# A change to a kernel

A Trainium2 kernel in raw Bass. Each change is traced through the code before it is run; then its result is given, and at the end why.

## The inputs

From the reference program:

~~~python
D_MODEL = 1024
BATCH = 1
SEQ = 512
DEPTH = 2
CHUNK = 64
N_META = 16
D_FF = 2816
N_BRANCH = 3
BRANCH_W = 512
RW_HEADS = 8
RW_HEAD = 64
RW_LORA_W = 64
RW_LORA_A = 64
RW_LORA_G = 128
RW_COLS = 3 * BRANCH_W + RW_LORA_W + RW_LORA_A + RW_LORA_G
RW_GN_EPS = 64e-5
ML_HEADS = 4
ML_HEAD = 128
ML_CONV = 4
ML_CHUNK = 64
ML_COLS = 4 * BRANCH_W + 2 * ML_HEADS
DSA_HEADS = 8
DSA_HEAD = 64
DSA_LATENT = 128
IDX_HEADS = 8
IDX_HEAD = 64
TOPK_MAX = 256
QBLOCK = 128
DSA_COLS = BRANCH_W + DSA_LATENT + IDX_HEADS * IDX_HEAD + IDX_HEAD + IDX_HEADS
GATE_COLS = N_BRANCH * D_MODEL
N_IN = RW_COLS + ML_COLS + DSA_COLS + GATE_COLS
NORM_EPS = 1e-6
kernel_name = "hybrid_rwkv7_mlstm_dsa_macaron_encoder"
_drawn_inputs = setup_inputs
def setup_inputs(seed: int = 0) -> dict:
    key = jax.random.key(seed)
    ks = iter(jax.random.split(key, 32))
    f32 = jnp.float32
    def nrm(shape, scale):
        return jax.random.normal(next(ks), shape, f32) * scale
    return {
        "x": nrm((BATCH, SEQ, D_MODEL), 1.0),
        "meta_tokens": nrm((N_META, D_MODEL), 1.0),
        "norm_gain": 1.0 + nrm((DEPTH, 6, D_MODEL), 0.02),
        "ffn_w_in": nrm((DEPTH, 2, D_MODEL, 2 * D_FF), D_MODEL ** -0.5),
        "ffn_w_out": nrm((DEPTH, 2, D_FF, D_MODEL), D_FF ** -0.5),
        "w_in": nrm((DEPTH, D_MODEL, N_IN), D_MODEL ** -0.5),
        "rw_mu": jax.random.uniform(next(ks), (DEPTH, RW_COLS), f32),
        "rw_w0": jnp.linspace(-6.5, -1.5, BRANCH_W, dtype=f32) + nrm((DEPTH, BRANCH_W), 0.1),
        "rw_w_up": nrm((DEPTH, RW_LORA_W, BRANCH_W), RW_LORA_W ** -0.5),
        "rw_a0": nrm((DEPTH, BRANCH_W), 0.1),
        "rw_a_up": nrm((DEPTH, RW_LORA_A, BRANCH_W), RW_LORA_A ** -0.5),
        "rw_g_up": nrm((DEPTH, RW_LORA_G, BRANCH_W), RW_LORA_G ** -0.5),
        "rw_k_k": 0.85 + nrm((DEPTH, BRANCH_W), 0.02),
        "rw_k_a": 1.0 + nrm((DEPTH, BRANCH_W), 0.02),
        "rw_r_k": nrm((DEPTH, RW_HEADS, RW_HEAD), 0.1),
        "rw_gn_gain": 1.0 + nrm((DEPTH, BRANCH_W), 0.02),
        "rw_gn_bias": nrm((DEPTH, BRANCH_W), 0.02),
        "ml_conv_w": nrm((DEPTH, ML_CONV, 2 * BRANCH_W), ML_CONV ** -0.5),
        "ml_conv_b": nrm((DEPTH, 2 * BRANCH_W), 0.02),
        "ml_i_bias": nrm((DEPTH, ML_HEADS), 0.1),
        "ml_f_bias": jnp.linspace(3.0, 6.0, ML_HEADS, dtype=f32) + nrm((DEPTH, ML_HEADS), 0.1),
        "ml_norm_gain": 1.0 + nrm((DEPTH, BRANCH_W), 0.02),
        "dsa_kv_norm": 1.0 + nrm((DEPTH, DSA_LATENT), 0.02),
        "dsa_w_uk": nrm((DEPTH, DSA_HEADS, DSA_HEAD, DSA_LATENT), DSA_HEAD ** -0.5),
        "dsa_w_uv": nrm((DEPTH, DSA_HEADS, DSA_LATENT, DSA_HEAD), DSA_LATENT ** -0.5),
        "w_branch": nrm((DEPTH, N_BRANCH, BRANCH_W, D_MODEL), BRANCH_W ** -0.5),
        "w_out": nrm((DEPTH, D_MODEL, D_MODEL), D_MODEL ** -0.5),
    }
def setup_inputs(seed=0):
    import zlib
    import numpy as np
    out = dict(_drawn_inputs(seed))
    spreads = {}
    factors = {'rw_k_k': 3.073,
     'rw_gn_gain': 2.938,
     'ml_conv_b': 2.812,
     'ml_i_bias': 64.0,
     'ml_norm_gain': 2.836,
     'dsa_kv_norm': 3.766}
    for name, (base, spread) in spreads.items():
        noise = np.random.default_rng([zlib.crc32(name.encode()), seed]).standard_normal(out[name].shape)
        drawn = base * np.exp(spread * noise) if base else spread * noise
        out[name] = __import__('jax').numpy.asarray(drawn.astype(out[name].dtype))
    for name, factor in factors.items():
        out[name] = (out[name] * factor).astype(out[name].dtype)
    return out
~~~

## The kernel

This version passes the check below. Parts that the changes do not touch are left out, as marked.

~~~python
import math
from contextlib import ExitStack
import numpy as np
import concourse.bass as bass
from concourse import mybir
F32 = mybir.dt.float32
F32R = mybir.dt.float32r
ALU = mybir.AluOpType
ACT = mybir.ActivationFunctionType
AX = mybir.AxisListType.X
ds = bass.ds
P = 128
D_MODEL, SEQ, N_META, DEPTH, D_FF = 1024, 512, 16, 2, 2816
T = SEQ + N_META
# ... lines 15 to 22 left out
C_GATE = C_KIDX + 64 + 8
N_IN = C_GATE + 3 * D_MODEL
EPS = 1e-6
# ... lines 26 to 31 stand in the diff
DECAY = -math.exp(-0.5)
G_NORM, G_CONVW, G_CONVB, G_MU, G_W0, G_A0, G_KK, G_KA, G_RK, G_GG, G_GB, G_MLN, G_KVN = (
    0, 48, 80, 88, 102, 106, 110, 114, 118, 122, 126, 130, 134)
G_END = 135
T_R, T_K, T_V, T_WA, T_G = 0, 4, 8, 12, 13
# ... lines 37 to 41 left out
class Chain:
# ... lines 43 to 48 left out
    def enter(self, i, per):
        self.start, self.per = self.n, per
        self.base = i * per
    def leave(self, count):
        assert self.n - self.start == self.per, (self.n - self.start, self.per)
        self.n = self.start + count * self.per
        self.base = 0
def build_program(nc, x, meta_tokens, norm_gain, ffn_w_in, ffn_w_out, w_in, rw_mu, rw_w0, rw_w_up,
# ... lines 57 to 60 left out
    with ctx:
# ... lines 62 to 66 left out
        def S(name):
            if name not in named:
                named[name] = sem(name)
            return named[name]
        def sb(stack, name, shape, dt=F32):
            names[name] = names.get(name, 0) + 1
            return stack.enter_context(nc.sbuf_tensor(f"{name}_{names[name]}", shape, dt))
        PS = ctx.enter_context(nc.psum_tensor("PS", [P, 8, 512], F32))
# ... lines 75 to 83 left out
        eye2 = sb(ctx, "eye2", [P, 64])
# ... lines 85 to 102 left out
        def high_part(act, n, land, W, WH, w, k):
# ... lines 104 to 106 left out
            nc.scalar.activation(WH[:, w, 0:k], W[:, w, 0:k], ACT.Copy).then_inc(S("high"), 1)
        def low_part(g, n, W, WH, WL, w, k):
            g.wait_ge(S("high"), n + 1)
            g.sem_inc(S("pool_passed"), 1)
# ... lines 111 to 115 left out
                def _(sp):
                    numbers = [s.num for s in sems]
                    assert numbers == list(range(numbers[0], numbers[0] + len(numbers)))
                    sp.sem_clear(range(numbers[0], numbers[-1] + 1))
# ... lines 120 to 142 left out
                def _(sp):
                    sp.dma_start(xt[0:N_META, 0, :], meta_tokens).then_inc(loaded, 16)
                    for j in range(4):
                        sp.dma_start(xt[:, 1 + j, :], x[0, j * P:(j + 1) * P, :]).then_inc(loaded, 16)
# ... lines 147 to 191 left out
                def _(v):
                    for f in range(KD):
                        v.wait_ge(ev["pe_to_dve"], f + 1)
                        b = 2 * (f % 4)
                        nc.vector.tensor_copy(h[:, f, 0:400], PS[:, b, 0:400])
                        nc.vector.tensor_copy(h[:, f, 400:T], PS[:, b + 1, 0:T - 400]).then_inc(ev["dve_to_pe"], 1)
        def phase_params(st, l):
            pa = sb(st, "pa", [P, P])
            pb = sb(st, "pb", [P, P])
            def rows(src, n):
# ... lines 202 to 225 left out
                def _(pe):
                    pe.wait_ge(loaded, 13 * 16)
                    nc.tensor.transpose(PS[:, 0, 0:G_MU], pa[0:G_MU, :], ident[0:G_MU, 0:G_MU])
                    n = G_END - G_MU
                    nc.tensor.transpose(PS[:, 0, G_MU:G_END], pb[0:n, :], ident[0:n, 0:n]
                                        ).then_inc(ev["pe_to_dve"], 1)
                @block.vector
                def _(v):
                    v.wait_ge(ev["pe_to_dve"], 1)
                    nc.vector.tensor_copy(prm[:], PS[:, 0, 0:G_END]).then_inc(dve_own, 1)
        class Norms:
# ... lines 237 to 243 left out
            def scalar(self, act):
# ... lines 245 to 254 left out
                if self.pre is not None:
                    for k in range(KD):
                        act.wait_ge(S("normed"), k + 1)
                        nc.scalar.activation(uh[:, k], self.ring[k % 4], ACT.Copy).then_inc(S("u_high"), 1)
# ... lines 259 to 354 left out
                def _(act):
                    norms.scalar(act)
                @block.tensor
                def _(pe):
                    norms.tensor(pe)
                @block.vector
                def _(v):
                    norms.vector(v)
                @block.gpsimd
                def _(g):
                    norms.gpsimd(g)
        def phase_ffn_in(hh, hl, l, which, post, pre):
            with ExitStack() as st:
                W, WH, WL = weight_buffers(st, KD)
                sg = sb(st, "sg", [P, 2, T])
# ... lines 370 to 384 left out
                    def _(g):
                        norms.gpsimd(g)
                        with g.Fori(0, NI) as i:
                            for s in range(4):
                                low_part(g, 4 * i + s, W, WH, WL, s % 2, KD)
# ... lines 390 to 453 left out
                    def _(g):
                        with g.Fori(0, NI) as i:
                            for s in range(4):
                                low_part(g, 4 * i + s, W, WH, WL, s % 2, KH)
                    @block.scalar
                    def _(act):
                        with act.Fori(0, NI) as i:
                            for s in range(4):
                                high_part(act, 4 * i + s, 32 * i + 16 * (s // 2) + 16, W, WH, s % 2, KH)
# ... lines 463 to 487 left out
        def phase_proj(pj, tok, w, xh, xl, l, c0, n, small_too, post=None, pre=None):
            with ExitStack() as st:
# ... lines 490 to 497 left out
                with nc.Block() as block:
                    @block.sync
                    def _(sp):
                        sp.sem_inc(S("split"), 2)
                        with sp.Fori(0, NI) as i:
                            for s in range(2):
# ... lines 504 to 506 left out
                                sp.dma_start(W[:, s, 0:KD], wv[:, :, ds(c, P)]).then_inc(landed[s], 16)
# ... lines 508 to 539 left out
                    def _(pe):
# ... lines 541 to 558 left out
                        if small_too:
                            tile(n, w_small, lambda t, k: flatw(t, w_small)[:, k, 0:P])
                            for j, (t0, m) in enumerate(QT):
                                for k in range(KD):
                                    sm = lambda t: flatw(t, w_small)[:, k, P:P + 16]
                                    tk = lambda t: t[:, k, t0:t0 + P]
# ... lines 565 to 588 left out
        def phase_merge(y_of, mh, ml, l, st):
# ... lines 590 to 596 left out
            with nc.Block() as block:
                @block.sync
                def _(sp):
                    sp.sem_inc(S("split"), 2)
                    sp.sem_inc(S("projected"), 2)
                    with sp.Fori(0, NI) as i:
                        for s in range(6):
# ... lines 604 to 606 left out
                            sp.dma_start(W[:, s % 2], wv[:, :, ds(c, P)]).then_inc(landed[s % 2], 16)
                            if s % 3 == 0:
# ... lines 609 to 611 left out
                                sp.dma_start(WB[:, s // 3], wb[:, :, ds(c, P)]).then_inc(landed[2 + s // 3], 16)
                @block.gpsimd
                def _(g):
                    with g.Fori(0, NI) as i:
                        for s in range(6):
                            low_part(g, 6 * i + s, W, WH, WL, s % 2, KD)
# ... lines 618 to 660 left out
                def _(v):
                    with v.Fori(0, NI) as i:
                        for m in range(2):
# ... lines 664 to 673 left out
                            nc.vector.tensor_tensor(acc[:, 0], acc[:, 0], acc[:, 1], ALU.add).then_inc(dve_own, 1)
# ... lines 675 to 685 left out
        def phase_end(st):
            ot = sb(st, "ot", [P, 4, D_MODEL])
            with nc.Block() as block:
# ... lines 689 to 701 left out
                def _(v):
                    for n in range(8):
                        v.wait_ge(ev["pe_to_dve"], n + 1)
                        nc.vector.tensor_copy(ot[:, n // 2, (n % 2) * 512:(n % 2) * 512 + 512], PS[:, n % 4, :]
                                              ).then_inc(ev["dve_to_pe"], 1)
                @block.sync
                def _(sp):
                    for j in range(4):
                        sp.wait_ge(ev["dve_to_pe"], 2 * j + 2)
                        sp.dma_start(out[0, j * P:(j + 1) * P, :], ot[:, j, :]).then_inc(stored, 16)
                    sp.wait_ge(stored, 64)
        def phase_rwkv(pj, tok, y_of, l, st):
            s1, s2, s3 = (sb(st, f"rw_s{i}", [P, 4, T]) for i in range(3))
            gup = sb(st, "gup", [P, BW])
            rq = sb(st, "rw_rq", [P, 8 * len(ST_)])
            early = st.enter_context(ExitStack())
            s4 = sb(early, "rw_s3", [P, 4, T])
            lora = sb(early, "lora", [P, BW])
            th = sb(early, "th", [P, T])
            omka = sb(early, "omka", [P, 4])
            wide = sb(early, "wide", [P, 4, len(ST_), P])
            def widen(wide, name):
                for m in range(4):
                    nc.vector.tensor_copy(
                        wide[:, m].rearrange("p j (b n) -> p j b n", b=2),
                        rq[:].rearrange("p (j c) -> p j c", c=8)[:, :, 2 * m:2 * m + 2].unsqueeze(3)
                        .broadcast_to([P, len(ST_), 2, 64])).then_inc(S(name), 1)
            per_parity = half_ones[:].rearrange("p (a b) -> p a b", b=64)[:, :, 0]
            r_, k_, v_ = pj[:, T_R:T_R + 4], pj[:, T_K:T_K + 4], pj[:, T_V:T_V + 4]
            yb, a_, kh = y_of
            fl = lambda t: t.rearrange("p a n -> p (a n)")
            col = lambda c, m: prm[:, c + m:c + m + 1]
            bank2 = lambda m: PS[:, 2 * m:2 * m + 2, 0:H2]
            with nc.Block() as block:
                @block.sync
                def _(sp):
                    for dst, src in ((lora[0:64], rw_w_up), (lora[64:P], rw_a_up), (gup[:], rw_g_up)):
                        sp.dma_start(dst, src[ds(l, 1)].rearrange("a k n -> (a k) n")).then_inc(loaded, 16)
                @block.vector
                def _(v):
                    own = Chain(v, dve_own)
                    for t0, n in ((T_WA, 2), (T_R, 4), (T_K, 4), (T_V, 4)):
                        p = pj[:, t0:t0 + n]
                        own(nc.vector.tensor_tensor(s1[:, 0:n, 1:T], p[:, :, 0:T - 1], p[:, :, 1:T], ALU.subtract))
                        own(nc.vector.tensor_scalar(s1[:, 0:n, 0:1], p[:, :, 0:1], -1.0, None, ALU.mult))
                        for m in range(n):
                            own(nc.vector.scalar_tensor_tensor(
                                out=pj[:, t0 + m], in0=s1[:, m], scalar=col(G_MU, t0 + m), in1=pj[:, t0 + m],
# ... lines 750 to 755 stand in the diff
                        own(nc.vector.tensor_scalar(kh[:, m], k_[:, m], col(G_KK, m), None, ALU.mult))
                    v.sem_inc(S("kappa"), 1)
                    v.wait_ge(S("sigmoid_w"), 4)
                    own(nc.vector.tensor_scalar(s1[:], s1[:], DECAY, None, ALU.mult))
# ... lines 760 to 769 left out
                    for m in range(4):
                        v.wait_ge(S("kappa_spread"), m + 1)
                        own(nc.vector.tensor_tensor(kh[:, m], kh[:, m], spread(m), ALU.mult))
                    own(nc.vector.tensor_scalar(omka[:], prm[:, G_KA:G_KA + 4], -1.0, 1.0, ALU.mult, ALU.add))
                    v.wait_ge(S("sigmoid_a"), 4)
                    for m in range(4):
# ... lines 776 to 782 stand in the diff
                    act.wait_ge(S("inner_mixed"), 1)
                    nc.scalar.activation(th[64:P], pj[64:P, T_WA], ACT.Copy)
# ... lines 785 to 791 left out
                    for m in range(4):
                        act.wait_ge(S("lora_a"), m + 1)
                        nc.scalar.activation(halves(a_[:, m]), bank2(m), ACT.Sigmoid, bias=col(G_A0, m)
                                             ).then_inc(S("sigmoid_a"), 1)
                    nc.scalar.activation(s4[:], kh, ACT.Square).then_inc(S("kappa_squares"), 1)
                    act.wait_ge(S("logs"), 1)
# ... lines 798 to 804 stand in the diff
                def _(pe):
                    pe.wait_ge(loaded, 48)
                    pe.wait_ge(S("th"), 1)
                    for b, name in ((0, "lora_w"), (64, "lora_a")):
# ... lines 809 to 817 left out
                    token_sums(lambda m: s4[:, m], per_parity, 2).then_inc(S("kappa_sums"), 1)
                    for m in range(4):
                        pe.wait_ge(S("kappa_wide"), m + 1)
                        token_spread(lambda j: wide[:, m, j], m).then_inc(S("kappa_spread"), 1)
# ... lines 822 to 885 stand in the diff
                           flat(causal[:]).unsqueeze(1).broadcast_to([P, GC, 320]), ALU.mult
# ... lines 887 to 893 stand in the diff
                        v.sem_inc(S("powers"), 1)
                        v.wait_ge(S("squared"), 3 * g + 2)
# ... lines 896 to 905 stand in the diff
                        nc.vector.tensor_copy(n8[:], nps[:, :, 0])
                        own(tt(za[:], zps, zb[:], ALU.add))
# ... lines 908 to 1100 stand in the diff
            with nc.Block() as block:
                y = yb
                @block.vector
                def _(v):
                    own = Chain(v, dve_own)
                    v.wait_ge(S("sum_y"), 1)
                    for m in range(4):
                        own(nc.vector.tensor_scalar(halves(s1[:, m]), bank2(m), -1.0 / 64, None, ALU.mult))
                    v.sem_inc(S("sum_y_out"), 1)
                    own(nc.vector.tensor_tensor(y, y, s1[:], ALU.add))
                    v.sem_inc(S("centred"), 1)
                    for m in range(4):
                        own(nc.vector.scalar_tensor_tensor(out=s2[:, m], in0=r_[:, m], scalar=col(G_RK, m),
                                                           in1=k_[:, m], op0=ALU.mult, op1=ALU.mult))
                    v.sem_inc(S("bonus_terms"), 1)
                    v.wait_ge(S("sum_sq"), 1)
                    own(token_sums_out(rq, 2, 1.0 / 64, GN_EPS, ALU.mult, ALU.add))
                    own(nc.vector.reciprocal(rq[:], rq[:]))
                    v.sem_inc(S("var_recip"), 1)
# ... lines 1120 to 1136 left out
                def _(act):
                    act.wait_ge(S("centred"), 1)
                    nc.scalar.activation(s3[:], y, ACT.Square).then_inc(S("y_squares"), 1)
                    act.wait_ge(S("var_recip"), 1)
                    nc.scalar.activation(rq[:], rq[:], ACT.Sqrt).then_inc(S("var_rsqrt"), 1)
                @block.tensor
                def _(pe):
# ... lines 1144 to 1152 left out
                    token_sums(lambda m: s3[:, m], per_parity, 2).then_inc(S("sum_sq"), 1)
# ... lines 1154 to 1161 left out
        def phase_dsa(pj, tok, y_of, l, st):
# ... lines 1163 to 1178 left out
            flat = lambda b: PS[:, b:b + 2].rearrange("p a n -> p (a n)")
# ... lines 1180 to 1183 left out
            with nc.Block() as block:
                @block.sync
                def _(sp):
                    for b in range(2):
                        sp.dma_start(wuk[64 * b:64 * b + 64],
                                     dsa_w_uk[ds(l, 1)].rearrange("o (a b) d c -> b d (o a) c", b=2)[b]
                                     ).then_inc(loaded, 16)
                    sp.dma_start(wuv[:], dsa_w_uv[ds(l, 1)].rearrange("o h c d -> c (o h) d")).then_inc(loaded, 16)
# ... lines 1192 to 1238 left out
            with nc.Block() as block:
                @block.tensor
                def _(pe):
# ... lines 1242 to 1253 left out
                    for j, (t0, n) in enumerate(QT):
# ... lines 1255 to 1267 left out
                        def values(hd):
# ... lines 1269 to 1272 left out
                            for m in range(j + 1):
                                k0, kn = QT[m]
                                dst = PS[0:kn, 5, 0:n] if m == 0 else PS[0:kn, 4, (m - 1) * P:(m - 1) * P + n]
# ... lines 1276 to 1278 left out
                            if e >= 1:
                                pe.wait_ge(S("value"), e)
# ... lines 1281 to 1291 left out
                        pe.wait_ge(S("value"), (j + 1) * H)
# ... lines 1293 to 1300 left out
                def _(act):
                    for j, (t0, n) in enumerate(QT):
# ... lines 1303 to 1318 left out
                        for hd in range(H):
# ... lines 1320 to 1333 left out
                            nc.scalar.activation(ot[:, hd, 0:n], PS[:, 6, 0:n], ACT.Copy).then_inc(S("value"), 1)
# ... lines 1335 to 1396 left out
        def phase_mlstm(pj, tok, y_of, l, st):
# ... lines 1398 to 1412 left out
            flat = lambda b: PS[:, b:b + 2].rearrange("p a n -> p (a n)")
# ... lines 1414 to 1418 left out
                def _(sp):
                    for c, src in enumerate((ml_i_bias, ml_f_bias)):
                        sp.dma_start(ibf[:, c:c + 1], src[ds(l, 1)].rearrange("a h -> h a")).then_inc(loaded, 16)
# ... lines 1422 to 1498 left out
            with nc.Block() as block:
                steps = [(hd, i) for hd in range(H) for i in range(NS)]
                @block.tensor
                def _(pe):
# ... lines 1503 to 1521 left out
                    for e, (hd, i) in enumerate(steps):
# ... lines 1523 to 1526 left out
                        for j in range(i, NS):
                            t0, m = ST_[j]
                            nc.tensor.matmul(PS[0:m, 6, 4 * j + hd:4 * j + hd + 1], ss[0:n, e % 2, t0:t0 + m],
                                             ones[0:n, 0:1], start=i == 0 and j == 0, stop=j == i,
                                             skip_group_check=True)
# ... lines 1532 to 1545 left out
                def _(v):
                    own = Chain(v, dve_own)
                    tt = nc.vector.tensor_tensor
# ... lines 1549 to 1616 left out
                def _(g):
                    for e, (hd, i) in enumerate(steps):
                        s0, n = ST_[i]
                        g.wait_ge(S("decay_exp"), e + 1)
                        d = dd[0:n, e % 2, s0:s0 + n]
                        g.affine_select(out=d, in_=d, compare_op=ALU.is_ge, fill=0.0, base=0, pattern=[[1, n]],
                                        channel_multiplier=-1).then_inc(S("decay"), 1)
# ... lines 1624 to 1681 left out
~~~

## The check

Each version is built for the chip and then run in the instruction-level simulator with its race detector on. The run must end, and the outputs must be finite and agree with the reference within bounds. A version can fail by a data race, a semaphore race, a deadlock, NaN or inf, wrong values, a read of memory that it has not written, or a refusal by the build. The simulator fills memory that was never written with NaN and refuses most reads of bytes that still belong to an earlier tile. The race detector takes semaphore waits and drains, with what follows from them, as order. Queue order serves between TensorE's matmuls and transposes, except in the row-tile case below; on another engine it does not order a compute instruction's write after an earlier compute instruction's read, whatever the distance. It also counts as data races, when nothing orders them, two engines on one PSUM bank and 32-partition quadrant, reads included; two matmuls from different row tiles of one tiling mode into one bank and quadrant; and two Pool instructions in which different Q7 cores both read or both write the same 16 partitions, the cores being counted from each operand's start partition. A wait on an engine's compute instruction covers its earlier compute instructions. Most reads of SBUF or PSUM bytes last written under another tensor's name are refused, padding included.

## Change 1, to the kernel above

~~~diff
--- before.py
+++ after.py
@@ -26,6 +26,7 @@
 GN_EPS = 64e-5
 CH = 16
 GC = 3
+NC = T // CH
 NG = T // (CH * GC)
 TOPK = 128
 FILL, TAKEN, NEG = -3.0e38, -3.3e38, -1.0e30
@@ -750,6 +751,8 @@
                                 op0=ALU.mult, op1=ALU.add))
                         if t0 == T_WA:
                             v.sem_inc(S("inner_mixed"), 1)
+                        if t0 == T_R:
+                            v.sem_inc(S("r_mixed"), 1)
                     own(nc.vector.memset(s3[:], 1.0))
                     own(nc.vector.memset(fl(s3[:]).rearrange("p (c t) -> p c t", t=CH)[:, :, 0:1], 0.0))
                     for m in range(4):
@@ -776,7 +779,21 @@
                         own(nc.vector.tensor_scalar(s4[:, m], a_[:, m], col(G_KA, m), omka[:, m:m + 1],
                                                     ALU.mult, ALU.add))
                     own(nc.vector.tensor_tensor(k_, k_, s4[:], ALU.mult))
+                    v.wait_ge(S("decays"), 1)
+                    own(nc.vector.tensor_tensor(k_, k_, s3[:], ALU.mult))
                     own(nc.vector.tensor_tensor(a_, a_, kh, ALU.mult))
+                    own(nc.vector.tensor_tensor(a_, a_, s3[:], ALU.mult))
+                    own(nc.vector.tensor_tensor(kh, kh, s1[:], ALU.mult))
+                    ends = fl(s2[:]).rearrange("p (c t) -> p c t", t=CH)[:, :, CH - 1:CH].broadcast_to([P, 4 * NC, CH])
+                    chunks = lambda t: fl(t).rearrange("p (c t) -> p c t", t=CH)
+                    nc.vector.tensor_tensor(chunks(s3[:]), chunks(k_), ends, ALU.mult)
+                    own(nc.vector.scalar_tensor_tensor(out=chunks(s1[:]), in0=chunks(a_), scalar=-1.0, in1=ends,
+                                                       op0=ALU.mult, op1=ALU.mult))
+                @block.gpsimd
+                def _(g):
+                    g.wait_ge(S("decays"), 1)
+                    g.wait_ge(S("r_mixed"), 1)
+                    g.tensor_tensor(r_, r_, s2[:], ALU.mult).then_inc(S("r_scaled"), 1)
                 @block.scalar
                 def _(act):
                     own = Chain(act, act_own)
@@ -798,7 +815,7 @@
                     nc.scalar.activation(s3[:], s2[:], ACT.Exp, scale=-1.0).then_inc(S("exps"), 1)
                     act.wait_ge(S("exps"), 1)
                     nc.scalar.activation(s2[:], s2[:], ACT.Exp)
-                    nc.scalar.activation(s1[:], s1[:], ACT.Exp)
+                    nc.scalar.activation(s1[:], s1[:], ACT.Exp).then_inc(S("decays"), 1)
                     act.wait_ge(S("kappa_recip"), 1)
                     nc.scalar.activation(rq[:], rq[:], ACT.Sqrt).then_inc(S("kappa_rsqrt"), 1)
                 @block.tensor
@@ -822,64 +839,44 @@
             clear()
             early.close()
             rec = st.enter_context(ExitStack())
-            stage = sb(rec, "stage", [P, 2, GC, 7, 64])
-            stage_bd = sb(rec, "stage_bd", [P, GC, 3, P])
             sg = sb(rec, "sg", [P, 2, GC, 5, 64])
-            tk = sb(rec, "tk", [P, GC, 2, 64])
-            v_bd = sb(rec, "v_bd", [P, 2, GC, P])
-            tk_bd = sb(rec, "tk_bd", [P, GC, 2, P])
+            tk = sb(rec, "tk", [P, 2, GC, 3, 64])
             rr = sb(rec, "rr", [P, GC, P])
             bm, vm, um, mm, nn = (sb(rec, n, [P, GC, 4, 64]) for n in ("bm", "vm", "um", "mm", "nn"))
             n2, n4 = (sb(rec, n, [P, GC, 2, 64]) for n in ("n2", "n4"))
             n8, za, zb, qp = (sb(rec, n, [P, GC, 64]) for n in ("n8", "za", "zb", "qp"))
-            xx = sb(rec, "xx", [P, GC, P])
-            xx_bd = sb(rec, "xx_bd", [P, GC, 2, P])
+            xx = sb(rec, "xx", [P, GC, 2, 64])
             state = sb(rec, "state", [P, 4, 64])
-            kC, kB, kP, kQ, kV, kBt, kCt = range(7)
-            PAR = ((0, slice(0, 64)), (1, slice(64, P)))
+            V, BT, CT = range(3)
+            X_P, X_V = range(2)
+            PAR = (slice(0, 64), slice(64, P))
             gw = GC * CH
             tps = PS[:, 3:5].rearrange("p a b -> p (a b)")[:, 0:768].rearrange("p (c k n) -> p c k n", c=GC, k=4)
             nps = PS[:, 5, 0:GC * P].rearrange("p (c k n) -> p c k n", c=GC, k=2)
+            solved = PS[:, 5, 0:GC * P].rearrange("p (c k n) -> p c k n", c=GC, k=2)
             wps = PS[:, 0, 0:GC * 64].rearrange("p (c n) -> p c n", c=GC)
             zps = PS[:, 1, 256:256 + GC * 64].rearrange("p (c n) -> p c n", c=GC)
             sps = PS[:, 6, 0:256].rearrange("p (a n) -> p a n", a=4)
             yps = PS[:, 7, 0:GC * 64].rearrange("p (c n) -> p c n", c=GC)
             n_ps = (PS[:, 3, 0:256], PS[:, 3, 256:512], PS[:, 4, 0:256])
             flat = lambda t: t.rearrange("p a n -> p (a n)")
+            def tokens(t, g, c):
+                t0 = g * gw + c * CH
+                return t[:, :, t0:t0 + CH]
             with nc.Block() as block:
                 @block.vector
                 def _(v):
                     own = Chain(v, dve_own)
                     tt = nc.vector.tensor_tensor
-                    def stage_now(g, s):
-                        grp = lambda t: t[:, :, ds(g * gw, gw)].rearrange("p a (c t) -> p c a t", c=GC)
-                        for kind, a, b in ((kC, k_, s3[:]), (kB, a_, s3[:]), (kP, kh, s1[:]), (kQ, r_, s2[:])):
-                            for c in range(GC):
-                                last = tt(stage[:, s, c, kind].rearrange("p (a t) -> p a t", a=4),
-                                          grp(a)[:, c], grp(b)[:, c], ALU.mult)
-                        own(last)
-                        v.sem_inc(S("staged"), 1)
-                    def stage_rest(g, s):
-                        grp = lambda t: t[:, :, ds(g * gw, gw)].rearrange("p a (c t) -> p c a t", c=GC)
-                        stg = lambda c, kind: stage[:, s, c, kind].rearrange("p (a t) -> p a t", a=4)
-                        for c in range(GC):
-                            w = grp(s2[:])[:, c, :, CH - 1:CH].broadcast_to([P, 4, CH])
-                            nc.vector.tensor_copy(stg(c, kV), grp(v_)[:, c])
-                            nc.vector.scalar_tensor_tensor(out=stg(c, kBt), in0=stg(c, kB), scalar=-1.0, in1=w,
-                                                           op0=ALU.mult, op1=ALU.mult)
-                            last = tt(stg(c, kCt), stg(c, kC), w, ALU.mult)
-                        last.then_inc(S("staged_rest"), 1)
                     def add_inputs(p, c):
                         v.wait_ge(S("stepped"), GC * p + c + 1)
                         if c == 0:
                             v.wait_ge(S("inputs_out"), p + 1)
                         tt(state[:], sps, nn[:, c], ALU.add).then_inc(S("state"), 1)
-                    def group(g, s, prev, nxt):
-                        if nxt:
-                            if prev:
-                                v.wait_ge(S("turned"), g)
-                            stage_now(g + 1, 1 - s)
-                        if prev:
+                    nc.vector.memset(state[:], 0.0).then_inc(S("state"), 1)
+                    for g in range(NG):
+                        s = g % 2
+                        if g:
                             add_inputs(g - 1, 0)
                         v.wait_ge(S("products"), g + 1)
                         tt(sg[:, s].rearrange("p c k n -> p c (k n)"), PS[:, 0:GC, 0:320],
@@ -887,7 +884,7 @@
                            ).then_inc(S("masked"), 1)
                         v.wait_ge(S("masked"), g + 1)
                         own(tt(za[:], sg[:, s, :, 0], eye2[:].unsqueeze(1).broadcast_to([P, GC, 64]), ALU.add))
-                        if prev:
+                        if g:
                             add_inputs(g - 1, 1)
                         v.wait_ge(S("squared"), 3 * g + 1)
                         own(nc.vector.tensor_copy(n2[:], nps))
@@ -896,10 +893,10 @@
                         nc.vector.tensor_copy(n4[:], nps)
                         own(tt(zb[:], zps, za[:], ALU.add))
                         v.sem_inc(S("powers"), 1)
-                        if prev:
+                        if g:
                             add_inputs(g - 1, 2)
                         for c in range(GC):
-                            w = s2[:, :, ds(g * gw + (c + 1) * CH - 1, 1)]
+                            w = s2[:, :, g * gw + (c + 1) * CH - 1:g * gw + (c + 1) * CH]
                             tt(mm[:, c], eye2[:].unsqueeze(1).broadcast_to([P, 4, 64]),
                                w.broadcast_to([P, 4, 64]), ALU.mult)
                         v.wait_ge(S("squared"), 3 * g + 3)
@@ -908,193 +905,142 @@
                         v.sem_inc(S("powers"), 1)
                         v.wait_ge(S("last_factor"), g + 1)
                         tt(zb[:], zps, za[:], ALU.add).then_inc(S("inverse"), 1)
-                        if nxt:
-                            stage_rest(g + 1, 1 - s)
                         v.wait_ge(S("solution"), g + 1)
-                        tt(um[:], xx[:, :, 64:P].unsqueeze(2).broadcast_to([P, GC, 4, 64]),
+                        tt(um[:], xx[:, :, X_V].unsqueeze(2).broadcast_to([P, GC, 4, 64]),
                            pairmask[:].unsqueeze(1).broadcast_to([P, GC, 4, 64]), ALU.mult
                            ).then_inc(S("solution_masked"), 1)
                         v.wait_ge(S("transfer"), g + 1)
-                        tt(qp[:], zps, stage[:, s, :, kQ], ALU.add)
+                        for c in range(GC):
+                            tt(qp[:, c].rearrange("p (a t) -> p a t", a=4), zps[:, c].rearrange("p (a t) -> p a t", a=4),
+                               tokens(r_, g, c), ALU.add)
                         own(tt(mm[:].rearrange("p c a n -> p c (a n)"), mm[:].rearrange("p c a n -> p c (a n)"),
                                PS[:, 0:GC, 0:256], ALU.add))
                         v.sem_inc(S("transfer_out"), 1)
-                    nc.vector.memset(state[:], 0.0).then_inc(S("state"), 1)
-                    stage_now(0, 0)
-                    stage_rest(0, 0)
-                    group(0, 0, False, True)
-                    with v.Fori(0, (NG - 3) // 2) as i:
-                        own.enter(i, 12)
-                        group(2 * i + 1, 1, True, True)
-                        group(2 * i + 2, 0, True, True)
-                    own.leave((NG - 3) // 2)
-                    group(NG - 2, 1, True, True)
-                    group(NG - 1, 0, True, False)
                     for c in range(GC):
                         add_inputs(NG - 1, c)
                 @block.scalar
                 def _(act):
                     copy = lambda dst, src: nc.scalar.activation(dst, src, ACT.Copy)
-                    def stage_diagonal(g, s):
-                        act.wait_ge(S("staged"), g + 1)
-                        for b, sl in PAR:
-                            last = copy(stage_bd[sl, :, :, sl], stage[sl, s, :, kC:kP + 1])
-                        last.then_inc(S("staged_diagonal"), 1)
                     def y_out(p):
                         act.wait_ge(S("stepped"), GC * p + GC)
                         for c in range(GC):
-                            last = copy(yb[:, 0:4, ds(p * gw + c * CH, CH)],
-                                        yps[:, c].rearrange("p (a t) -> p a t", a=4))
+                            last = copy(tokens(yb, p, c), yps[:, c].rearrange("p (a t) -> p a t", a=4))
                         last.then_inc(S("y_out"), 1)
-                    def group(g, s, prev, nxt):
+                    for g in range(NG):
+                        s = g % 2
                         act.wait_ge(S("turned"), g + 1)
-                        copy(tk[:], tps[:, :, 1:3])
-                        copy(rr[:, :, 0:64], tps[:, :, 0]).then_inc(S("rows"), 1)
-                        for b, sl in PAR:
-                            copy(v_bd[sl, s, :, sl], tps[sl, :, 1])
-                            last = copy(tk_bd[sl, :, :, sl], tps[sl, :, 2:4])
-                        last.then_inc(S("rows_diagonal"), 1)
+                        copy(tk[:, s], tps[:, :, 1:4]).then_inc(S("rows"), 1)
+                        copy(rr[:, :, 0:64], tps[:, :, 0])
                         act.wait_ge(S("read_in"), g + 1)
                         copy(rr[:, :, 64:P], wps).then_inc(S("sides"), 1)
-                        if prev:
+                        if g:
                             y_out(g - 1)
-                        if nxt:
-                            stage_diagonal(g + 1, 1 - s)
                         act.wait_ge(S("solved"), g + 1)
-                        solved = PS[:, 5, 0:GC * P].rearrange("p (c n) -> p c n", c=GC)
                         copy(xx[:], solved).then_inc(S("solution"), 1)
-                        for b, sl in PAR:
-                            last = copy(xx_bd[sl, :, :, sl], solved[sl].rearrange("p c (k n) -> p c k n", k=2))
-                        last.then_inc(S("solution_diagonal"), 1)
                         act.wait_ge(S("inputs"), g + 1)
                         copy(nn[:].rearrange("p c a n -> p (c a n)"),
                              PS[:, 3:5].rearrange("p a b -> p (a b)")[:, 0:768]).then_inc(S("inputs_out"), 1)
-                    act.wait_ge(S("zeros"), 1)
-                    stage_diagonal(0, 0)
-                    group(0, 0, False, True)
-                    with act.Fori(0, (NG - 3) // 2) as i:
-                        group(2 * i + 1, 1, True, True)
-                        group(2 * i + 2, 0, True, True)
-                    group(NG - 2, 1, True, True)
-                    group(NG - 1, 0, True, False)
                     y_out(NG - 1)
                 @block.gpsimd
-                def _(g):
-                    for t in (stage_bd, v_bd, tk_bd, xx_bd):
-                        last = g.memset(t[:], 0.0)
-                    last.then_inc(S("zeros"), 1)
+                def _(p):
                     msk = pairmask[:].unsqueeze(1).broadcast_to([P, GC, 4, 64])
-                    with g.Fori(0, NG) as i:
-                        g.wait_ge(S("rows"), i + 1)
-                        g.sem_inc(S("pool_passed"), 1)
-                        g.tensor_tensor(bm[:], tk[:, :, 1].unsqueeze(2).broadcast_to([P, GC, 4, 64]), msk, ALU.mult)
-                        g.tensor_tensor(vm[:], tk[:, :, 0].unsqueeze(2).broadcast_to([P, GC, 4, 64]), msk, ALU.mult
-                                        ).then_inc(S("rows_masked"), 1)
+                    for g in range(NG):
+                        p.wait_ge(S("rows"), g + 1)
+                        if g:
+                            p.wait_ge(S("inputs"), g)
+                        p.tensor_tensor(bm[:], tk[:, g % 2, :, BT].unsqueeze(2).broadcast_to([P, GC, 4, 64]), msk,
+                                        ALU.mult)
+                        p.tensor_tensor(vm[:], tk[:, g % 2, :, V].unsqueeze(2).broadcast_to([P, GC, 4, 64]), msk,
+                                        ALU.mult).then_inc(S("rows_masked"), 1)
                 @block.tensor
                 def _(pe):
-                    mmul = nc.tensor.matmul
-                    def whole(dst, lhs, rhs, start=True, stop=True):
-                        return mmul(dst, lhs, rhs, start=start, stop=stop, skip_group_check=True)
-                    def both(fn):
-                        for b, sl in PAR:
-                            last = fn(sl)
+                    def both(dst, lhs, rhs, start=True, stop=True):
+                        for sl in PAR:
+                            last = nc.tensor.matmul(dst(sl), lhs(sl), rhs(sl), start=start, stop=stop,
+                                                    skip_group_check=True)
                         return last
-                    def wait(name, value):
-                        pe.wait_ge(S(name), value)
-                        pe.sem_inc(S("pe_passed"), 1)
                     def step(p, s, c):
                         if c == 0:
-                            wait("y_out", p + 1)
-                            wait("transfer_out", p + 1)
-                        whole(yps[:, c], v_bd[:, s, c], sg[:, s, c, 3], stop=False)
-                        whole(yps[:, c], xx_bd[:, c, 1], sg[:, s, c, 1], start=False, stop=False)
-                        wait("state", GC * p + c + 1)
+                            if p:
+                                pe.wait_ge(S("y_out"), p)
+                            pe.wait_ge(S("transfer_out"), p + 1)
+                        both(lambda sl: yps[sl, c], lambda sl: tk[sl, s, c, V], lambda sl: sg[sl, s, c, 3], stop=False)
+                        both(lambda sl: yps[sl, c], lambda sl: xx[sl, c, X_V], lambda sl: sg[sl, s, c, 1], start=False,
+                             stop=False)
+                        pe.wait_ge(S("state"), GC * p + c + 1)
                         for a in range(4):
-                            both(lambda sl: mmul(sps[sl, a], mm[sl, c, a], state[sl, a],
-                                                 start=True, stop=True))
+                            both(lambda sl: sps[sl, a], lambda sl: mm[sl, c, a], lambda sl: state[sl, a])
                         for a in range(4):
-                            last = both(lambda sl: mmul(yps[sl, c, a * CH:(a + 1) * CH], state[sl, a],
-                                                        qp[sl, c, a * CH:(a + 1) * CH], start=False,
-                                                        stop=a == 3, skip_group_check=True))
+                            last = both(lambda sl: yps[sl, c, a * CH:(a + 1) * CH], lambda sl: state[sl, a],
+                                        lambda sl: qp[sl, c, a * CH:(a + 1) * CH], start=False, stop=a == 3)
                         last.then_inc(S("stepped"), 1)
-                    def group(g, s, prev, nxt):
-                        if prev:
+                    for g in range(NG):
+                        s = g % 2
+                        if g:
                             step(g - 1, 1 - s, 0)
-                        wait("staged_diagonal", g + 1)
                         for c in range(GC):
-                            for k, rhs, c0, n in ((1, slice(kP, kQ + 1), 0, 128), (0, slice(kP, kQ + 1), 128, 128),
-                                                  (2, slice(kB, kB + 1), 256, 64)):
-                                last = whole(PS[:, c, c0:c0 + n], stage_bd[:, c, k], flat(stage[:, s, c, rhs]))
+                            for k, lhs, rhs in ((0, a_, kh), (1, a_, r_), (2, k_, kh), (3, k_, r_), (4, kh, a_)):
+                                last = both(lambda sl: PS[sl, c, 64 * k:64 * k + 64],
+                                            lambda sl: tokens(lhs[sl], g, c), lambda sl: tokens(rhs[sl], g, c))
                         last.then_inc(S("products"), 1)
-                        if prev:
-                            wait("inputs_out", g)
-                        wait("staged_rest", g + 1)
+                        if g:
+                            pe.wait_ge(S("inputs_out"), g)
                         for c in range(GC):
-                            whole(tps[:, c, 0], stage_bd[:, c, 2], eye2[:])
-                            for k, kind in ((1, kV), (2, kBt), (3, kCt)):
-                                last = both(lambda sl: mmul(tps[sl, c, k], stage[sl, s, c, kind], eye2[sl],
-                                                            start=True, stop=True))
+                            for k, src in ((0, kh), (1, v_), (2, s1[:]), (3, s3[:])):
+                                last = both(lambda sl: tps[sl, c, k], lambda sl: tokens(src[sl], g, c),
+                                            lambda sl: eye2[sl])
                         last.then_inc(S("turned"), 1)
-                        if prev:
+                        if g:
                             step(g - 1, 1 - s, 1)
-                        wait("masked", g + 1)
+                        pe.wait_ge(S("masked"), g + 1)
                         for c in range(GC):
-                            both(lambda sl: mmul(nps[sl, c, 0], sg[sl, s, c, 0], sg[sl, s, c, 4],
-                                                 start=True, stop=True))
-                            last = both(lambda sl: mmul(nps[sl, c, 1], sg[sl, s, c, 4], sg[sl, s, c, 0],
-                                                        start=True, stop=True))
+                            both(lambda sl: nps[sl, c, 0], lambda sl: sg[sl, s, c, 0], lambda sl: sg[sl, s, c, 4])
+                            last = both(lambda sl: nps[sl, c, 1], lambda sl: sg[sl, s, c, 4], lambda sl: sg[sl, s, c, 0])
                         last.then_inc(S("squared"), 1)
-                        wait("rows", g + 1)
+                        pe.wait_ge(S("rows"), g + 1)
                         for c in range(GC):
-                            last = both(lambda sl: mmul(wps[sl, c], sg[sl, s, c, 2], tk[sl, c, 0],
-                                                        start=True, stop=True))
+                            last = both(lambda sl: wps[sl, c], lambda sl: sg[sl, s, c, 2], lambda sl: tk[sl, s, c, V])
                         last.then_inc(S("read_in"), 1)
-                        wait("powers", 3 * g + 1)
+                        pe.wait_ge(S("powers"), 3 * g + 1)
                         for c in range(GC):
-                            both(lambda sl: mmul(nps[sl, c, 0], n2[sl, c, 1], n2[sl, c, 0], start=True, stop=True))
-                            both(lambda sl: mmul(nps[sl, c, 1], n2[sl, c, 0], n2[sl, c, 1], start=True, stop=True))
-                            last = both(lambda sl: mmul(zps[sl, c], n2[sl, c, 0], za[sl, c], start=True, stop=True))
+                            both(lambda sl: nps[sl, c, 0], lambda sl: n2[sl, c, 1], lambda sl: n2[sl, c, 0])
+                            both(lambda sl: nps[sl, c, 1], lambda sl: n2[sl, c, 0], lambda sl: n2[sl, c, 1])
+                            last = both(lambda sl: zps[sl, c], lambda sl: n2[sl, c, 0], lambda sl: za[sl, c])
                         last.then_inc(S("squared"), 1)
-                        if prev:
+                        if g:
                             step(g - 1, 1 - s, 2)
-                        wait("powers", 3 * g + 2)
+                        pe.wait_ge(S("powers"), 3 * g + 2)
                         for c in range(GC):
-                            both(lambda sl: mmul(nps[sl, c, 0], n4[sl, c, 1], n4[sl, c, 0], start=True, stop=True))
-                            last = both(lambda sl: mmul(zps[sl, c], n4[sl, c, 0], zb[sl, c], start=True, stop=True))
+                            both(lambda sl: nps[sl, c, 0], lambda sl: n4[sl, c, 1], lambda sl: n4[sl, c, 0])
+                            last = both(lambda sl: zps[sl, c], lambda sl: n4[sl, c, 0], lambda sl: zb[sl, c])
                         last.then_inc(S("squared"), 1)
-                        wait("powers", 3 * g + 3)
+                        pe.wait_ge(S("powers"), 3 * g + 3)
                         for c in range(GC):
-                            last = both(lambda sl: mmul(zps[sl, c], n8[sl, c], za[sl, c], start=True, stop=True))
+                            last = both(lambda sl: zps[sl, c], lambda sl: n8[sl, c], lambda sl: za[sl, c])
                         last.then_inc(S("last_factor"), 1)
-                        wait("sides", g + 1)
-                        wait("inverse", g + 1)
+                        pe.wait_ge(S("sides"), g + 1)
+                        pe.wait_ge(S("inverse"), g + 1)
                         for c in range(GC):
-                            last = both(lambda sl: mmul(PS[sl, 5, c * P:(c + 1) * P], zb[sl, c], rr[sl, c],
-                                                        start=True, stop=True))
+                            last = both(lambda sl: PS[sl, 5, c * P:(c + 1) * P], lambda sl: zb[sl, c],
+                                        lambda sl: rr[sl, c])
                         last.then_inc(S("solved"), 1)
-                        wait("rows_diagonal", g + 1)
-                        wait("rows_masked", g + 1)
+                        pe.wait_ge(S("rows_masked"), g + 1)
                         for c in range(GC):
-                            whole(n_ps[c], tk_bd[:, c, 1], flat(vm[:, c]), start=c != 1, stop=False)
-                        wait("solution_diagonal", g + 1)
+                            both(lambda sl: n_ps[c][sl], lambda sl: tk[sl, s, c, CT], lambda sl: flat(vm[sl, c]),
+                                 start=c != 1, stop=False)
+                        pe.wait_ge(S("solution"), g + 1)
                         for c in range(GC):
-                            whole(zps[:, c], xx_bd[:, c, 0], sg[:, s, c, 1])
-                            last = whole(PS[:, c, 0:256], xx_bd[:, c, 0], flat(bm[:, c]))
+                            both(lambda sl: zps[sl, c], lambda sl: xx[sl, c, X_P], lambda sl: sg[sl, s, c, 1])
+                            last = both(lambda sl: PS[sl, c, 0:256], lambda sl: xx[sl, c, X_P],
+                                        lambda sl: flat(bm[sl, c]))
                         last.then_inc(S("transfer"), 1)
-                        wait("solution_masked", g + 1)
+                        pe.wait_ge(S("solution_masked"), g + 1)
                         for c in range(GC):
-                            last = whole(n_ps[c], tk_bd[:, c, 0], flat(um[:, c]),
-                                         start=False)
+                            last = both(lambda sl: n_ps[c][sl], lambda sl: tk[sl, s, c, BT],
+                                        lambda sl: flat(um[sl, c]), start=False)
                         last.then_inc(S("inputs"), 1)
-                    pe.sem_inc(S("y_out"), 1)
-                    group(0, 0, False, True)
-                    with pe.Fori(0, (NG - 3) // 2) as i:
-                        group(2 * i + 1, 1, True, True)
-                        group(2 * i + 2, 0, True, True)
-                    group(NG - 2, 1, True, True)
-                    group(NG - 1, 0, True, False)
                     for c in range(GC):
-                        step(NG - 1, 0, c)
+                        step(NG - 1, (NG - 1) % 2, c)
             clear()
             rec.close()
             wide = sb(st, "wide", [P, 4, len(ST_), P])
~~~

### Trace

1. Hunks in order.
- Constants: `NC = T // CH`, with T = 528 and CH = 16, so NC = 33 and NG = 11.
- Mixing: a `r_mixed` increment after the T_R rows.
- Vector tail of the first block: k_, a_ and kh are scaled in place by s3, s3 and s1; s3 and s1 are then rewritten from k_, a_ and the chunk ends of s2.
- New Pool block: r_ *= s2, increments `r_scaled`.
- ACT: `decays` on the s1 exponential.
- Allocations: stage, stage_bd, v_bd, tk_bd and xx_bd go; tk becomes [P,2,3,3,64] and xx [P,3,2,64].
- Vector, ACT, Pool and PE: Fori loops become Python loops over 11 groups. `staged*`, `rows_diagonal`, `solution_diagonal`, `zeros` and the `*_passed` increments of this block go. PE matmuls run in two 64-partition halves.

2. Is the in-place scaling of the first block ordered? ACT runs s3 = exp(-s2), waits `exps`, then s2 = exp(s2), then s1 = exp(s1) with `decays`. A wait on `decays` covers the two earlier instructions, so DVE and Pool see final s1, s2 and s3. DVE multiplies k_ by s3, a_ by kh, a_ by s3, kh by s1, each through `own`. a_ takes kh before kh is scaled, as the old kB (a_·s3) and kP (kh·s1) need. The rewrite of s3 follows the `own` on the last reader of s3, and the rewrite of s1 follows the `own` on kh·s1. ACT's square of kh was already finished before `kappa_squares`. Ordered.

3. Shapes of `ends`: fl(s2) is 4·528 = 2112 elements, 132 chunks of 16, and 528 is 33 chunks exactly, so no chunk crosses a row. The slice CH-1 gives [P,132,1], broadcast to [P,132,16]. The result s3 = k_·s3·w is the old kCt, and s1 = -a_·s3·w is the old kBt. The values agree.

4. Pool and r_: can the scaling meet the DVE mixing? `r_mixed` is raised after the `own` calls of the four T_R rows, the same form as `inner_mixed`. The later DVE rounds write T_K and T_V, other bytes. Pool reads s2, which nobody writes after `decays`. Both operands are SBUF and start at partition 0, so each core stays on its own 16 partitions.

5. `r_scaled` has no printed waiter, while the next block reads r_ on PE and DVE. Does the block end order it? The passing `prm` copy in phase_params increments dve_own with no wait after it, and the last y_out of the old loop had count NG+1 while PE waited for at most NG; later blocks read both results. The `y_out` order can come only from the block boundary (or `clear()`, partly left out). The same boundary stands after the Pool block.

6. Does the last block need unscaled r_ and k_? `in0=r_[:, m] ... in1=k_[:, m]` forms the bonus from r·k. Now r carries exp(L) and k carries exp(-L) for the same token, with |L| at most 16·0.607, about 9.7. The factors cancel with rounding only. a_ and kh in lines 1120 to 1136 are not printed; the old block left a_ already multiplied by kh, so an intended later use is unlikely.

7. Deadlock in the first block: DVE already needed `kappa_rsqrt`, which ACT issues after the s1 exponential. The wait on `decays` is therefore met earlier on the same path. No new cycle.

8. PE products: five pairs a·kh, a·r, k·kh, k·r, kh·a go to columns 0, 64, 128, 192, 256 of banks 0 to 2. The old order was B·P, B·Q, C·P, C·Q, P·B. Equal. Operands are [64,4,16] patterns against a [64,64] output: 64 stationary columns and 64 moving ones. The engine takes a multi-dimensional pattern from one start partition; whether the builder insists on a two-dimensional shape is not printed, and this stays a residual risk. Halves land on partitions 0-63 and 64-127, so two row tiles never share a bank and quadrant.

9. Transposes: tps k = 0..3 from kh, v_, s1, s3 match kP, kV, kBt, kCt. tk takes 1:4 as V, BT, CT. rr's left half takes tps 0, so `X_P` is 0 and `X_V` is 1, matching the old xx 64:P for um.

10. `rows` now rises before the rr copy, which still reads banks 3 and 4. Can PE overwrite them? After `rows`, PE writes banks 0, 5, 1, 6 and 7, then waits `sides`, which ACT issues after rr. Only after that do the n_ps matmuls write banks 3 and 4. This closes.

11. Buffer reuse, at g = 0, 5 and 10.
- tk[s]: its slot at g = 5 was last used for g = 3. step(3,·) was issued in group 4, before `turned` 6, and PE passed `rows_masked` 4 in group 3. Free.
- xx, single: step(4,2) is issued before `solved` 6; um of group 4 precedes `solution_masked` 5, which PE waited for. Free.
- bm and vm: Pool waits `inputs` >= 5, counted after PE's reads in group 4.
- sg: products 6 follows every step of group 3.
- mm and qp: DVE rewrites after add_inputs(4,2), which waits `stepped` 15, the last reader.
- nn: ACT writes after `inputs` 6; PE reached that through `solution_masked` 6, behind all add_inputs(4,·).
- rr: `turned` 6 follows the `solved` reads of group 4.
At g = 0 the waits on earlier groups are skipped; at the end three steps of group 10 run with s = 0, equal to (NG-1) % 2.

12. Counts. y_out: the initial increment is gone, and `if p: pe.wait_ge(S("y_out"), p)` needs y_out(p-1), which is increment p. state: memset gives 1, step(p,c) needs 3p+c+1, and add_inputs supplies one per step. Banks: products of g reuse 0 to 2 after `transfer_out` g, waited in step(g-1,0). Tps waits `inputs_out` g. Bank 5 is rewritten after `solution` g.

13. Order of one middle group, g = 5. PE step(4,0), products, turned, step(4,1), then `masked`. DVE adds 0, masks, then adds 1. ACT goes rows, `read_in`, sides, then y_out(4), which needs `stepped` 15. PE reaches step(4,2) after `powers` 16 only, which needs no ACT work beyond `rows`. No cycle.

14. Accumulation bits. n_ps with `start=c != 1`: c = 0 clears bank 3 on each half's own quadrants, c = 1 finds its bits clear and overwrites, and c = 2 has bank 4. No other start touches banks 3 and 4 before the um matmuls add. In bank 7, each c group ends before the next `start`. zps and PS[:,1,0:256] share bank 1 but are single matmuls, so cleared bits lose nothing.

15. DVE same-engine reads: the mm writes are covered by the following `own` on za before mm is added to. qp is covered by the `own` on mm before `transfer_out`. Chain without `enter` is the form used by the other phases.

16. Fresh memory: tk, rr, xx, sg, nn and the masks are each written whole before a read, so the removed zero fills are not missed. SBUF use shrinks.

17. Weighing: no fault was met. The riskiest accesses are PE's reads of r_ after the Pool scaling, closed by the block boundary that step 5 leans on, and the early `rows`, closed by `pe.wait_ge(S("sides"), g + 1)`. What remains is a builder shape check on the [64,4,16] matmul operands. The forecast is a pass.

Verdict before the run: it passes the check (chance of passing: 80 in 100).

### Result

The version was refused by the build.

~~~text
AssertionError: matmul: the stationary operand (lhsT) lowers to [[4224, 64], [528, 4], [1, 16]], which must be a [K, M] pattern with exactly one free dimension (got 3 dims including the partition dim); slice or rearrange lhsT so its free dims merge (the compiler back end: "RHS AP can only have one free dimension")
  line 1598, in build_program: branch(pj, tok, y_of, l, st2)
  line 955, in phase_rwkv: @block.tensor
  line 983, in _: last = both(lambda sl: PS[sl, c, 64 * k:64 * k + 64],
  line 959, in both: last = nc.tensor.matmul(dst(sl), lhs(sl), rhs(sl), start=start, stop=stop,
~~~

## Trying a fix

Step 8 left this shape open. The message says that `lhsT` must have one free dimension. It lowers to `[528, 4], [1, 16]` because `tokens` cuts CH = 16 columns from four rows of T = 528, and 16 is not 528, so the two do not merge. The change set this off with `tokens(lhs[sl], g, c)` in the products. `tokens(src[sl], g, c)` in the transposes has the same slip. The repair here is to supply 64 adjacent elements per chunk while leaving `r_`, `k_` and `v_` in row order for later blocks. A compact per-group copy on Pool does that without the removed block-diagonal buffers. `r_` is copied too, so the moving operands are flat. Pool must signal PE; its existing `rows` wait frees the single buffer.

~~~diff
--- before.py
+++ after.py
@@ -841,4 +841,5 @@
             rec = st.enter_context(ExitStack())
             sg = sb(rec, "sg", [P, 2, GC, 5, 64])
+            stage = sb(rec, "stage", [P, GC, 7, 64])
             tk = sb(rec, "tk", [P, 2, GC, 3, 64])
             rr = sb(rec, "rr", [P, GC, P])
@@ -946,4 +947,9 @@
                     msk = pairmask[:].unsqueeze(1).broadcast_to([P, GC, 4, 64])
                     for g in range(NG):
+                        for c in range(GC):
+                            for k, src in enumerate((kh, r_, a_, k_, v_, s1[:], s3[:])):
+                                last = p.tensor_copy(stage[:, c, k].rearrange("p (a t) -> p a t", a=4),
+                                                     tokens(src, g, c))
+                        last.then_inc(S("staged"), 1)
                         p.wait_ge(S("rows"), g + 1)
                         if g:
@@ -979,14 +985,15 @@
                         if g:
                             step(g - 1, 1 - s, 0)
+                        pe.wait_ge(S("staged"), g + 1)
                         for c in range(GC):
-                            for k, lhs, rhs in ((0, a_, kh), (1, a_, r_), (2, k_, kh), (3, k_, r_), (4, kh, a_)):
+                            for k, lhs, rhs in ((0, 2, 0), (1, 2, 1), (2, 3, 0), (3, 3, 1), (4, 0, 2)):
                                 last = both(lambda sl: PS[sl, c, 64 * k:64 * k + 64],
-                                            lambda sl: tokens(lhs[sl], g, c), lambda sl: tokens(rhs[sl], g, c))
+                                            lambda sl: stage[sl, c, lhs], lambda sl: stage[sl, c, rhs])
                         last.then_inc(S("products"), 1)
                         if g:
                             pe.wait_ge(S("inputs_out"), g)
                         for c in range(GC):
-                            for k, src in ((0, kh), (1, v_), (2, s1[:]), (3, s3[:])):
-                                last = both(lambda sl: tps[sl, c, k], lambda sl: tokens(src[sl], g, c),
+                            for k, src in ((0, 0), (1, 4), (2, 5), (3, 6)):
+                                last = both(lambda sl: tps[sl, c, k], lambda sl: stage[sl, c, src],
                                             lambda sl: eye2[sl])
                         last.then_inc(S("turned"), 1)
~~~

Every copied operand is one run of 64, so the stationary rule holds. PE waits for `staged` g + 1. Pool rewrites the buffer only after `rows` g, which follows `turned` g and PE's last reads. The buffer takes 5376 bytes per partition, less than the removed ones took. The risk is a second fault that the build refusal hid, in the in-place scaling or a left-out reader of `a_` or `kh`; a pass remains more likely. Chance of passing: 77 in 100.

The patched version passed the check.

The pass confirms that dense operands cure the refusal and that no second fault was hiding for the check; the patched version was not run on a chip. The message asks for one free dimension, so 64 elements at one even step would meet it too; they need not be adjacent, as the try had it. No run shows that the copy of `r_` was needed. The patch brings back a per-group staging copy, on Pool, and its single buffer can be refilled for the next group only after PE's transposes of the current group have read it. `s3` and `s1`, written out of place, could instead be stored chunk by chunk in the first block.

## Why change 1 failed

The rule comes from the message and concerns the layout of the stationary operand, not its count of columns: two free dims merge only where the outer step equals the inner step times the inner count. Before the change, PE's stationary operands from the staging, such as `stage_bd[:, c, k]` and `stage[sl, s, c, kind]`, were dense, because the vector lines had written each chunk into 64 adjacent elements of `stage`, from which ACT filled `stage_bd`.

On a chip. The build refuses this version, so no program exists and nothing reaches a chip.

The trace in hindsight. Step 8 saw the shape and did not decide it. It described the operands as "[64,4,16] patterns against a [64,64] output: 64 stationary columns and 64 moving ones" and left the builder's rule as "a residual risk". Counting 64 columns said nothing of whether they form one free dimension. The removed staging, which made each chunk dense before PE used it as lhsT, was a sign of what had to be replaced.

Step 9 checked which kind each transpose carries and never the pattern of its lhsT, which has the same two steps. Step 17 called two other accesses the riskiest, left this one as what remained, and forecast a pass over it.

Step 7 states that DVE needed `kappa_rsqrt`; no printed DVE line waits for it, so that rests on a left-out line. The orders that steps 11 to 13 argue for the single and double buffers held in the patched version's run.

To carry over. When a change drops a staging copy and feeds a strided slice straight to a matmul, write out the step and count of each free dim of lhsT and check that they merge into one.
